# A change to a kernel

A Trainium2 kernel in raw Bass. Each change is traced through the code before it is run; then its result is given, and at the end why.

## The inputs

From the reference program:

~~~python
D_MODEL = 1024
BATCH = 1
SEQ = 256
DEPTH = 2
DEC_BATCH = 8
DEC_SEQ = 1
PAST_LEN = 2048
PAGE_SIZE = 128
D_MIX = D_MODEL
W_A = D_MIX // 2
RG_BLOCKS = 8
RG_BW = W_A // RG_BLOCKS
CONV_W = 4
RG_C = 8.0
W_B = D_MIX - W_A
HG_HEADS = 4
HG_DK = W_B // HG_HEADS
HG_DV = W_B // HG_HEADS
HK = HG_HEADS * HG_DK
HG_CHUNK = 64
D_IN = 2 * W_A + 2 * HK + 2 * W_B
D_FF = ((8 * D_MODEL // 3 + 255) // 256) * 256
N_EXPERTS = 8
TOP_K = 2
N_DENSE = (DEPTH + 1) // 2
N_MOE = DEPTH // 2
EPS = 1e-6
kernel_name = "hymba_style_rglru_hgrn2_moe_adaln_decode"
F32 = jnp.float32
_drawn_inputs = setup_inputs
def setup_inputs(seed: int = 0) -> dict:
    key = jax.random.key(seed)
    ks = iter(jax.random.split(key, 40))
    def nrm(shape, scale=1.0):
        return jax.random.normal(next(ks), shape, F32) * scale
    u = jax.random.uniform(next(ks), (DEPTH, W_A), F32, minval=0.9, maxval=0.999)
    s = u ** (1.0 / RG_C)
    rg_lambda = jnp.log(s) - jnp.log1p(-s)
    return {
        "x_prompt": nrm((BATCH, SEQ, D_MODEL)),
        "x_sample": nrm((DEC_BATCH, DEC_SEQ, D_MODEL)),
        "c_prompt": nrm((BATCH, D_MODEL)),
        "c_sample": nrm((DEC_BATCH, D_MODEL)),
        "state_rglru_h": nrm((DEPTH, DEC_BATCH, W_A)),
        "state_rglru_conv": nrm((DEPTH, DEC_BATCH, CONV_W - 1, W_A)),
        "state_hgrn": nrm((DEPTH, DEC_BATCH, HG_HEADS, HG_DK, HG_DV), 0.5),
        "mod_w": nrm((DEPTH, D_MODEL, 6 * D_MODEL), 0.5 * D_MODEL ** -0.5),
        "mod_b": nrm((DEPTH, 6 * D_MODEL), 0.02),
        "norm1_g": 1.0 + nrm((DEPTH, D_MODEL), 0.02),
        "norm2_g": 1.0 + nrm((DEPTH, D_MODEL), 0.02),
        "w_in": nrm((DEPTH, D_MODEL, D_IN), D_MODEL ** -0.5),
        "conv_w": nrm((DEPTH, CONV_W, W_A), CONV_W ** -0.5),
        "conv_b": nrm((DEPTH, W_A), 0.02),
        "rg_wa": nrm((DEPTH, RG_BLOCKS, RG_BW, RG_BW), RG_BW ** -0.5),
        "rg_ba": nrm((DEPTH, W_A), 0.02),
        "rg_wx": nrm((DEPTH, RG_BLOCKS, RG_BW, RG_BW), RG_BW ** -0.5),
        "rg_bx": nrm((DEPTH, W_A), 0.02),
        "rg_lambda": rg_lambda,
        "rg_out_g": 1.0 + nrm((DEPTH, W_A), 0.02),
        "hg_lb_logits": nrm((DEPTH, HK), 0.1),
        "hg_norm_g": 1.0 + nrm((DEPTH, W_B), 0.02),
        "w_out": nrm((DEPTH, D_MIX, D_MODEL), D_MIX ** -0.5),
        "ffn_w1": nrm((N_DENSE, D_MODEL, D_FF), D_MODEL ** -0.5),
        "ffn_w3": nrm((N_DENSE, D_MODEL, D_FF), D_MODEL ** -0.5),
        "ffn_w2": nrm((N_DENSE, D_FF, D_MODEL), D_FF ** -0.5),
        "router_w": nrm((N_MOE, D_MODEL, N_EXPERTS), D_MODEL ** -0.5),
        "moe_w1": nrm((N_MOE, N_EXPERTS, D_MODEL, D_FF), D_MODEL ** -0.5),
        "moe_w3": nrm((N_MOE, N_EXPERTS, D_MODEL, D_FF), D_MODEL ** -0.5),
        "moe_w2": nrm((N_MOE, N_EXPERTS, D_FF, D_MODEL), D_FF ** -0.5),
        "final_g": 1.0 + nrm((D_MODEL,), 0.02),
    }
def setup_inputs(seed=0):
    import zlib
    import numpy as np
    out = dict(_drawn_inputs(seed))
    spreads = {}
    factors = {'norm1_g': 2.754,
     'norm2_g': 4.389,
     'rg_ba': 8.0,
     'rg_bx': 6.847,
     'rg_out_g': 23.43,
     'hg_norm_g': 8.0,
     'final_g': 7.749}
    for name, (base, spread) in spreads.items():
        noise = np.random.default_rng([zlib.crc32(name.encode()), seed]).standard_normal(out[name].shape)
        drawn = base * np.exp(spread * noise) if base else spread * noise
        out[name] = __import__('jax').numpy.asarray(drawn.astype(out[name].dtype))
    for name, factor in factors.items():
        out[name] = (out[name] * factor).astype(out[name].dtype)
    return out
~~~

## The kernel

This version passes the check below. Parts that the changes do not touch are left out, as marked.

~~~python
import concourse.bass as bass
from concourse import mybir
from contextlib import ExitStack
D = 1024
T = 256
NS = 8
N = T + NS
P = 128
KC = D // P
L = 2
WA = 512
AC = WA // P
H = 4
U = 3072 // P
F = 2816
FC = F // P
NE = 8
CW = 4
EPS = 1e-6
COND = 1 + NS
STRIP = 32
LOT = 128
MAXLOTS = NE + 2 * N // (LOT + 1)
G = F // 256
R = 9
SLAB = 2048
LEVELS = 8
def trunk(nc, a, o):
    fp32 = mybir.dt.float32
    i32 = mybir.dt.int32
    u32 = mybir.dt.uint32
    ALU = mybir.AluOpType
    ACT = mybir.ActivationFunctionType
    AX = mybir.AxisListType
    ctx = ExitStack()
    with ctx:
        def sb(name, shape, dt=fp32):
            return ctx.enter_context(nc.sbuf_tensor(name, shape, dt))
# ... lines 39 to 44 stand in the diff
        hT = sb("hT", [P, KC, N])
        par_at = nc.sbuf_base
        par = sb("par", [P, 5 * P])
        modT = sb("modT", [P, L, 6 * KC, COND])
        u_at = nc.sbuf_base
        uT = sb("uT", [P, U * N])
        mixed = nc.sbuf_base
        AT = sb("AT", [P, 2, H, P])
        ATx = sb("ATx", [P, H, P])
        vtok = sb("vtok", [P, 2, H, P])
        S = sb("S", [P, NS * H, P])
        oT = sb("oT", [P, H, N])
        bT = sb("bT", [P, H, T])
        y_at = nc.sbuf_base
        assert 4 * 3 * SLAB <= y_at - mixed - 4 * H * (N + T)
        yT = sb("yT", [P, KC, N])
        kept = nc.sbuf_base
        xaP = sb("xaP", [P, AC, CW - 1 + T])
        gw = sb("gw", [P, 2, AC, P])
        mixed_end = nc.sbuf_base
        short = nc.sbuf_base
        ar = sb("ar", [P, 7 * H * N])
        mask = sb("mask", [P, LEVELS, P], mybir.dt.uint8)
        ident = sb("ident", [P, P])
        ones = sb("ones", [P, P])
        mean = {w: sb(f"mean{w}", [P, P]) for w in (D, WA, P)}
        before = sb("before", [P, P])
        rtr = sb("rtr", [P, KC, NE])
        rs = sb("rs", [P, N])
        modA = sb("modA", [P, KC, COND])
        cond_flat = sb("cond", [P, KC * COND + STRIP - COND])
        strips = sb("strips", [P, COND])
        picks = sb("picks", [P, 4 * COND])
        lb = sb("lb", [P, L, H])
        omlb = sb("omlb", [P, L, H])
        coef = sb("coef", [P, L, AC])
        sm = sb("sm", [P, 16, 16])
        iota = sb("iota", [P, P])
        outc = sb("outc", [P, 80])
        eps = sb("eps", [P, 1])
        ridx = sb("ridx", [P, 3, NE], u32)
        gsl = sb("gsl", [P, 3, 2])
        wts = sb("wts", [P, 3, 2])
        tab = sb("tab", [P, 8], i32)
        gain2 = sb("second_gain", [P, KC, COND])
        rtrA = sb("router_by_gain", [P, KC, NE])
        xsA = sb("samples_by_gain", [P, KC, NS])
        lgc = sb("logit_parts", [P, 28])
        beyond = sb("beyond_last_token", [P, 1])
        f32r = mybir.dt.float32r
        def split_at(name, n, offset, words):
            return [[nc.alloc_sbuf_tensor_at(f"{name}_{part}{i}", [P, words], f32r,
                                             offset=offset + 4 * words * (2 * i + x))
                     for i in range(n)] for x, part in enumerate(("hi", "lo"))]
# ... lines 99 to 104 stand in the diff
        rt_flat = nc.alloc_sbuf_tensor_at("routing", [P, 24 * 3 * NE], fp32, offset=mixed + 6 * 4 * SLAB)
        assert 6 * 4 * SLAB + 4 * 24 * 3 * NE <= mixed_end - mixed
        (aH,), (aL,) = split_at("act", 1, short, 512)
        yrows = nc.alloc_sbuf_tensor_at("y_rows", [P, D], fp32, offset=short + 4 * 1024)
        yH = nc.alloc_sbuf_tensor_at("y_hi", [P, D], f32r, offset=short + 4 * 1024)
        yL = nc.alloc_sbuf_tensor_at("y_lo", [P, D], f32r, offset=short + 4 * 4608)
        ygated = nc.alloc_sbuf_tensor_at("y_gated", [P, D], fp32, offset=short + 4 * 5632)
        placed = nc.alloc_sbuf_tensor_at("placed", [P, 3 * P], f32r, offset=short + 4 * 3840)
        slot_hit = nc.alloc_sbuf_tensor_at("slot_hit", [P, 2, 3, P], fp32, offset=short + 4 * 3072)
        lot_hit = nc.alloc_sbuf_tensor_at("lot_hit", [P, 3, 2, 2 * MAXLOTS], fp32, offset=short + 4 * 3840)
        passed = nc.alloc_sbuf_tensor_at("lots_passed", [P, 3, 2, MAXLOTS + 1], fp32, offset=short + 4 * 4000)
        own_lot = nc.alloc_sbuf_tensor_at("own_lot", [P, 3, 2, MAXLOTS], fp32, offset=short + 4 * 4096)
        zero_rows = nc.alloc_sbuf_tensor_at("zero_rows", [P, 512], fp32, offset=mixed + 4 * (4 * SLAB + KC * N))
        xr = nc.alloc_sbuf_tensor_at("x_rows", [P, 2, D], fp32, offset=u_at + 4 * 3072)
        x8 = nc.alloc_sbuf_tensor_at("x_sample_rows", [P, D], fp32, offset=h_at)
        gate_p = nc.alloc_sbuf_tensor_at("gate_row_spread", [P, D], fp32, offset=h_at + 4 * D)
        fg_row = nc.alloc_sbuf_tensor_at("final_gain_row", [P, D], fp32, offset=x_at + 4 * D)
        squared = [nc.alloc_sbuf_tensor_at(f"squared_rows{j}", [P, D], fp32, offset=u_at + 4 * D * j) for j in range(2)]
        gate_slot = nc.alloc_sbuf_tensor_at("gate_rows_slots", [P, D], fp32, offset=u_at + 8 * D)
        tb = nc.alloc_sbuf_tensor_at("lot_tables", [P, 96], fp32, offset=u_at + 4 * 6208)
        tbi = nc.alloc_sbuf_tensor_at("lot_indices", [P, 32], u32, offset=u_at + 4 * 6304)
        assert 4 * (4 * SLAB + KC * N) <= kept - mixed
        fhH, fhL, faH, faL = (nc.alloc_sbuf_tensor_at(name, [P, n, N], f32r, offset=at_) for name, n, at_ in (
            ("h_hi", KC, mixed + 16 * SLAB), ("h_lo", KC, h_at), ("ffn_act_hi", FC, u_at),
            ("ffn_act_lo", FC, short)))
        ps = [ctx.enter_context(nc.psum_tensor(f"ps{i}", [P, 512], fp32)) for i in range(8)]
# ... lines 131 to 134 left out
        modrow = hT[:, :, :].rearrange("p c n -> p (c n)")[:, 0:512].rearrange("p (i n) -> p i n", i=2)
# ... lines 136 to 176 left out
        IT = 4 * R
# ... lines 178 to 187 left out
        row_home = {"hT": modrow,
# ... lines 189 to 192 left out
        full = [sem(f"slot_full{i}") for i in range(R)]
        used = sem("slab_used")
# ... lines 195 to 211 left out
        s_hs = sem("h_samples_ready")
        s_h = sem("h_ready")
# ... lines 214 to 238 left out
        s_vp = sem("v_transposed")
        s_v = sem("vtok_ready")
        s_kx = sem("ke_exp")
        s_ke = sem("ke_ready")
        s_kp = sem("ke_transposed")
        s_keT = sem("keT_ready")
        s_sf = sem("final_state_psum")
        s_sfs = sem("final_state_ready")
        s_op = sem("o_psum")
        s_o = sem("o_evacuated")
        s_vb = sem("v_broadcast")
        s_vbd = sem("v_broadcast_used")
        s_vk = sem("v_times_k")
        s_qf = sem("sample_q_times_f")
        s_sr = sem("sample_rows_psum")
        s_sre = sem("sample_rows_copied")
        s_osp = sem("o_sample_psum")
        s_osd = sem("o_sample_ready")
        s_os = sem("o_squared")
        s_oms = sem("o_mean_square")
        s_ors = sem("o_rsqrt")
        s_y = sem("y_ready")
        s_wp = sem("w_out_psum")
        s_x1 = sem("residual_chunk")
        s_x = sem("x_updated")
# ... lines 264 to 269 stand in the diff
        s_fs = sem("ffn_silu")
        s_fa = sem("ffn_act")
        s_faH = sem("ffn_act_hi")
        s_faL = sem("ffn_act_lo")
        s_fx = sem("ffn_down_used")
        s_fd = sem("last_ffn_first_block")
        s_lg = sem("logits_psum")
        s_htp = sem("h2_transposed")
        s_htk = sem("h2_rows_ready")
        s_ra = sem("router_by_gain_ready")
        s_xsA = sem("samples_by_gain_ready")
        s_lgk = sem("logit_shift_psum")
        s_lgs = sem("logit_shift")
        s_h2z = sem("h2_sample_rows_cleared")
        s_red = sem("router_exp_in")
        s_re = sem("router_exp")
        s_msk = sem("choice_mask")
        s_rk = sem("ranks_psum")
        s_tab = sem("lot_table")
        s_sel = sem("lot_choice")
        s_pkT = sem("picked_rows_turned_psum")
        s_pkd = sem("picked_rows_landed")
        s_hst = sem("h2_rows_stored")
        s_tbl = sem("table_steps")
        s_xtp = sem("table_and_rows_psum")
# ... lines 295 to 341 left out
        def slots(eng, i):
            def at(t):
                s = t % R
                per = len(range(s, LS, R))
                eng.wait_ge(full[s], i * (16 * per) + 16 * (LOADS[s] + t // R + 1))
                return ring[:, s, :]
# ... lines 348 to 350 left out
        def _(sp):
            loads = iter(LOAD_ORDER)
            def load(src, key):
                assert next(loads) == key
                s, n, prev = SLOT[key]
                if prev is not None:
                    sp.wait_ge(used, USED[prev])
                w = src.shape[1] * src.shape[2]
                dst = ring[:, s, 0:w].rearrange("p (k n) -> p k n", k=src.shape[1])
                sp.dma_start(dst, src).then_inc(full[s], 16)
# ... lines 361 to 368 left out
            for j in range(EARLY_SLABS):
                load(a["w_in"][0, ORDER_SLABS[j]], ("w_in", 0, j))
# ... lines 371 to 383 left out
            for l in range(L):
                fours(BEFORE_IN[l])
                for j, g in enumerate(ORDER_SLABS):
                    if l or j >= EARLY_SLABS:
                        load(a["w_in"][l, g], ("w_in", l, j))
# ... lines 389 to 398 left out
            def lot_slabs(e, i, first_lot):
                last = [None] * R
                for t in range(LS):
                    last[t % R] = t
                cur = list(last)
                new = [False] * R
                for t, (kind, b, h) in enumerate(LOT_ORDER):
                    s = t % R
                    if new[s]:
                        sp.wait_ge(s_lo, i * LS + cur[s] + 1)
                    elif first_lot:
                        sp.wait_ge(used, USED[HELD[s]])
# ... lines 411 to 414 left out
                    dst = ring[:, s, :]
                    sp.dma_start(dst, src).then_inc(full[s], 16)
# ... lines 417 to 430 left out
        def _(pool):
# ... lines 432 to 458 left out
            pool.wait_ge(used, FFN)
# ... lines 460 to 500 left out
            for j in range(2):
                for t, rows in enumerate((xr[:, 0, :], xr[:, 1, :], x8[0:NS, :])):
# ... lines 503 to 515 left out
        def _(pe):
            uses = iter(USE_ORDER)
            mm = nc.tensor.matmul
            def slab():
                s, n, _ = SLOT[next(uses)]
                pe.wait_ge(full[s], 16 * n)
                return ring[:, s, :]
            def warm(count):
                for _ in range(count):
# ... lines 525 to 540 left out
            def project():
# ... lines 542 to 549 left out
                last.then_inc(used, 1)
                mods[0] += 1
            def early(pair, blocks):
                for j in blocks:
                    s, n, _ = SLOT["w_in", 0, j // 2]
                    pe.wait_ge(full[s], 16 * n)
                    w = ring[:, s, 0:SLAB].rearrange("p (k n) -> p k n", k=KC)
                    for k in (2 * pair, 2 * pair + 1):
                        pe.wait_ge(s_h, k + 1)
                        last = mm(ps[EARLY_BANKS[j]][:, 0:N], w[:, k, j % 2 * P:(j % 2 + 1) * P], hT[:, k, :],
                                  start=(k == 0), stop=(k == KC - 1))
                    if k == KC - 1:
                        last.then_inc(s_up if j % 2 == 0 else used, 1)
            begun_four = []
            def project_four(g, chunks=range(KC)):
                if chunks[0] == 0:
                    begun_four[:] = [slab()[:, 0:2048].rearrange("p (k n) -> p k n", k=KC) for _ in range(4)]
# ... lines 567 to 572 left out
                if k == KC - 1:
                    last.then_inc(used, 4)
# ... lines 575 to 619 left out
            for _ in range(EARLY_SLABS):
# ... lines 621 to 649 left out
            def shift_logits():
                pe.wait_ge(s_rtr, 16)
                pe.wait_ge(s_vk, NS * L)
                for k in range(KC):
                    last = mm(ps[LOGITS[2]][0:NE, SHIFT_AT:SHIFT_AT + COND], rtr[:, k, :], modT[:, 1, 3 * KC + k, :],
                              start=(k == 0), stop=(k == KC - 1))
                last.then_inc(s_lgk, 1)
            def chunk_logits(c):
                if c == 0:
                    pe.wait_ge(s_ra, 1)
                pe.wait_ge(s_x1, KC + c + 1)
                for t in range(2):
                    mm(ps[LOGITS[t]][:, 0:NE], xT[:, c, t * P:(t + 1) * P], rtrA[:, c, :],
                       start=(c == 0), stop=(c == KC - 1))
            def layer(l):
                for g in BEFORE_IN[l]:
                    project_four(g, range(FOUR_SPLIT, KC))
                begun = len(EARLY_BANKS) if l == 0 else 0
                for j in range(begun, U):
                    if j % 2 == 0:
                        w = slab()[:, 0:SLAB].rearrange("p (k n) -> p k n", k=KC)
                    if j == begun and begun:
                        pe.wait_ge(s_mod, 1)
                    if j >= 3:
                        pe.wait_ge(s_u, U * l + j - 2)
# ... lines 675 to 681 stand in the diff
                                  start=(k == 0), stop=(k == KC - 1))
                    last.then_inc(s_up if j % 2 == 0 else used, 1)
                    if j == 1:
                        for g in BEFORE_IN[l]:
                            turn_four(g)
                    if j - 1 in FOUR_AFTER[l]:
                        turn_four(FOUR_AFTER[l][j - 1])
                    if j == 11 and j in FOUR_AFTER[l]:
                        level(l, LEVEL_AFTER[j])
                        project_four(FOUR_AFTER[l][j])
                        continue
                    if j in FOUR_AFTER[l]:
                        pe.wait_ge(s_tg, 8 * (l + 1))
                        project_four(FOUR_AFTER[l][j])
                    if j == GATES_AFTER:
                        gates(l)
                    if j in LEVEL_AFTER:
                        level(l, LEVEL_AFTER[j])
                    if j in V_AFTER:
                        t = V_AFTER[j]
                        pe.wait_ge(s_u, U * l + 20)
                        pe.wait_ge(s_tg, 8 * (l + 1))
                        pe.wait_ge(s_v, 2 * l + t)
                        pe.wait_ge(s_mod, MODS_BEFORE_V[l])
                        for h in range(H):
# ... lines 707 to 790 left out
                for g in range(4):
                    w = slab()[:, 0:2048].rearrange("p (k n) -> p k n", k=KC)
                    for m in range(2):
# ... lines 794 to 803 left out
                        else:
                            last.then_inc(used, 1)
# ... lines 806 to 822 left out
            def products(out, x, xl, w, wl, start, stop):
                mm(out, x, w, start=start, stop=False)
                mm(out, x, wl, start=False, stop=False)
                return mm(out, xl, w, start=False, stop=stop)
            def dense():
                for d in range(FS):
                    slab()
                    pe.wait_ge(s_fwL, d + 1)
                    if d < 2 * G:
# ... lines 832 to 836 left out
                        w, wl = (y[d % 2][:, :].rearrange("p (k n) -> p k n", k=KC) for y in (wH, wL))
                        steps = [(k, m) for k in range(KC) for m in range(2)] if d == 0 else \
                            [(k, m) for m in range(2) for k in range(KC)]
                        for k, m in steps:
                            if d == 0 and m == 0:
                                pe.wait_ge(s_fhL, k + 2)
                            ms = slice(m * P, (m + 1) * P)
                            last = products(ps[g % 2 * 4 + x * 2 + m][:, 0:N], w[:, k, ms], wl[:, k, ms],
                                            fhH[:, k, :], fhL[:, k, :], k == 0, k == KC - 1)
                    else:
# ... lines 847 to 854 left out
                        w, wl = (y[d % 2][:, 0:(k1 - k0) * 256].rearrange("p (k n) -> p k n", k=k1 - k0)
                                 for y in (wH, wL))
                        for m in range(2):
                            ms = slice(m * P, (m + 1) * P)
                            if m and d == FS - 1:
                                last.then_inc(s_fd, 1)
                            for k in range(k0, k1):
                                last = products(ps[(q + 1) % 2 * 4 + m][:, 0:N], w[:, k - k0, ms],
                                                wl[:, k - k0, ms], faH[:, k, :], faL[:, k, :],
                                                k == 0, k == FC - 1)
                    last.then_inc(used, 1)
# ... lines 866 to 871 left out
            def keep_busy(bank, count):
                for _ in range(count):
                    mm(bank[:, 0:N], mean[D][:], xT[:, 0, :], start=True, stop=True)
            def turn_tokens(t, q, chunks=range(4)):
                for c in chunks:
                    pe.wait_ge(s_h, 2 * KC + 4 * q + c + 1)
                    last = nc.tensor.transpose(ps[2 + 2 * t + q][0:ROWS[t], c * P:(c + 1) * P],
                                               hT[:, 4 * q + c, t * P:t * P + ROWS[t]], ident[:])
                if c == 3:
                    last.then_inc(s_htp, 1)
            def route():
# ... lines 883 to 890 left out
                for t, at in enumerate(ROOT_AT):
# ... lines 892 to 922 left out
            def lot_table():
                pe.wait_ge(s_tbl, 1)
                for n, (t, j) in enumerate((t, j) for t in range(3) for j in range(2)):
# ... lines 926 to 939 left out
            def lot_products(i, first=False, final=False):
                for t, (kind, b, h) in enumerate(LOT_ORDER):
# ... lines 942 to 945 left out
                    if kind < 2:
                        if b >= 2 and h == 0:
                            pe.wait_ge(s_mua, i * NB + b - 1)
                        ks = SLAB // WIDE[b]
                        h_, l_ = (x[t % 3][:, :].rearrange("p (k n) -> p k n", k=ks) for x in (wH, wL))
                        for k in range(ks):
                            kk = h * ks + k
                            last = products(ps[2 * kind + b % 2][:, 0:WIDE[b]], hgH[:, kk, :], hgL[:, kk, :],
                                            h_[:, k, :], l_[:, k, :], kk == 0, kk == KC - 1)
                    else:
# ... lines 956 to 962 left out
                        for m, n in [(m, n) for n in range(2) for m in range(2)] if halves_last else \
# ... lines 964 to 966 left out
                            last = products(ps[4 + n][:, :], aH[:, js], aL[:, js],
# ... lines 968 to 971 left out
                    last.then_inc(used, 1)
# ... lines 973 to 1019 left out
        def _(act_):
# ... lines 1021 to 1035 left out
            def mod_row(count):
                for n in range(rowed[0], rowed[0] + count):
                    act_.wait_ge(used, USED["mod", MOD_ORDER[n]])
                    A(row_home["vtok"][:, n % 2, :], mod_rows(n), ACT.Copy).then_inc(s_mev, 1)
                rowed[0] += count
            def copy_rows(groups):
                for g in groups:
                    act_.wait_ge(used, USED["mod", FIRST + 4 * g + 3])
                    A(four_row(g), four_rows, ACT.Copy).then_inc(s_mev, 4)
            act_.wait_ge(s_dve0, 1)
            A(sm[:, 1, 0:8], sm[:, 0, 0:8], ACT.Exp, scale=-1.0)
            A(sm[:, 3, 0:8], sm[:, 2, 0:8], ACT.Exp).then_inc(s_act0, 1)
            act_.wait_ge(s_xT, 16)
            for c in range(KC):
                A(squares[0][:, c, :], xT[:, c, :], ACT.Square).then_inc(s_sq, 1)
            nc.scalar.preload_act_table_set(LN_EXP)
            mod_row(2)
            act_.wait_ge(s_ms, 1)
            rsqrt(rs[:, :], ps[NORM_BANK[0]][:, 0:N]).then_inc(s_rs, 1)
            def square(n, c):
                A(squares[n][:, c, :], xT[:, c, :], ACT.Square).then_inc(s_sq, 1)
            def add_shift(l, which, chunks=range(KC)):
                for c in chunks:
                    act_.wait_ge(s_hm, KC * (2 * l + which) + c + 1)
                    A(hT[:, c, 0:T], hT[:, c, 0:T], ACT.Identity, bias=modT[:, l, 3 * which * KC + c, 0:1])\
                        .then_inc(s_h, 1)
            add_shift(0, 0, (0, 1))
            mod_row(3)
            add_shift(0, 0, (2, 3))
# ... lines 1065 to 1077 stand in the diff
                def level_exp(v):
                    act_.wait_ge(s_ld, LEVELS * l + v)
                    A(LD[v % 2], LD[v % 2], ACT.Exp).then_inc(s_le, 1)
                for j in range(U):
                    grp, m = ORDER[j // 4], j % 4
                    bank = ps[EARLY_BANKS[j] if l == 0 and j < len(EARLY_BANKS) else U_BANKS[j % 3]]
                    if j % 2 == 0:
                        act_.wait_ge(s_up, (U // 2) * l + j // 2 + 1)
                    else:
                        act_.wait_ge(used, USED["w_in", l, j // 2])
                    if grp == 0:
                        ch(A(u[:, m, T:N], bank[:, T:N], ACT.Copy))
                        A(xaP[:, m, CW - 1:], bank[:, 0:T], ACT.Copy).then_inc(s_u, 1)
                    else:
# ... lines 1092 to 1097 stand in the diff
                        nc.scalar.preload_act_table_set("natural_log")
                    if j == 6:
                        act_.wait_ge(s_f, l + 1)
                        A(oT[:, :, 0:T], oT[:, :, 0:T], ACT.Ln)
                        A(bT[:, :, :], bT[:, :, :], ACT.Ln, scale=2.0 ** 66).then_inc(s_lnf, 1)
                        nc.scalar.preload_act_table_set("exp_and_others")
                    if j == 4 and l == 0:
                        gate_weights(0)
                    if j == 7:
                        act_.wait_ge(s_u, U * l + 8)
                        A(g2, QB, ACT.Tanh, scale=0.5).then_inc(s_tq, 1)
                    if j == 8:
                        act_.dma_start(S[:, :, :], a["state_hgrn"][l])\
                            .then_inc(s_S, 16)
                    if j == GATES_AFTER:
                        for i in range(8):
                            act_.wait_ge(s_gp, 8 * l + i + 1)
                            c, w = divmod(i, 2)
                            bias = sm[:, 4 + w, AC * l + c:AC * l + c + 1]
                            A((rg, ig)[w][:, c, :], ps[GATE_BANKS[i % 3]][:, 0:N], ACT.Tanh, bias=bias,
                              scale=0.5).then_inc(s_tg, 1)
                    if j == GATES_AFTER + 1:
                        act_.wait_ge(s_rdy, l + 1)
                        for c in range(AC):
                            A(mu[:, c, :], rg[:, c, :], ACT.Tanh, scale=coef[:, l, c:c + 1])
# ... lines 1123 to 1135 left out
                    if j in V_AFTER:
                        t = V_AFTER[j]
                        act_.wait_ge(s_vp, 2 * l + t + 1)
                        A(vtok[:, t, :, :], ps[7][:, :].rearrange("p (h e) -> p h e", h=H), ACT.Copy)\
# ... lines 1140 to 1150 left out
                ch(A(keT[:, 0], ps[4][:, :].rearrange("p (h e) -> p h e", h=H), ACT.Copy))
                A(keT[:, 1], ps[5][:, :].rearrange("p (h e) -> p h e", h=H), ACT.Copy).then_inc(s_keT, 1)
# ... lines 1153 to 1155 left out
                for r in range(2):
                    act_.wait_ge(s_sr, 2 * l + r + 1)
                    A(orow[:, r], ps[2 + r][:, :], ACT.Copy).then_inc(s_sre, 1)
                act_.wait_ge(s_sf, l + 1)
                A(sfin, ps[5][:, :], ACT.Copy).then_inc(s_sfs, 1)
                act_.wait_ge(s_op, l + 1)
                act_.wait_ge(s_gb, l + 1)
                A(oT[:, 0:2, 0:T], ps[0][:, :].rearrange("p (h t) -> p h t", h=2), ACT.Copy)
                ch(A(oT[:, 2:4, 0:T], ps[1][:, :].rearrange("p (h t) -> p h t", h=2), ACT.Copy))
                def scale_v(b):
# ... lines 1166 to 1168 left out
                    for h in range(H):
                        ins = A(vbk[b % 2][:, h, :], ps[5 - b % 2][:, h * P:(h + 1) * P], ACT.Copy,
# ... lines 1171 to 1222 left out
            def ffn_slab(d):
                s_, loads, width = FFN_SLOT[d]
                act_.wait_ge(full[s_], 16 * loads)
                if d >= 2:
                    act_.wait_ge(used, FFN + d - 1)
                A(wH[d % 2][:, 0:width], ring[:, s_, 0:width], ACT.Copy).then_inc(s_fwH, 1)
            layer(0)
            act_.wait_ge(s_hs, 1)
            A(fhH[:, :, T:N], hT[:, :, T:N], ACT.Copy).then_inc(s_fhH, 1)
            for c in range(KC):
                act_.wait_ge(s_hm, KC + c + 1)
                A(fhH[:, c, 0:T], hT[:, c, 0:T], ACT.Identity, bias=modT[:, 0, 3 * KC + c, 0:1]).then_inc(s_fhH, 1)
            copy_rows(BEFORE_FFN)
            for d in range(2, FS):
# ... lines 1237 to 1251 left out
                if d % 2 == 0 and 4 <= d <= 2 * G + 2:
                    g = d // 2 - 2
                    for m in range(2):
                        act_.wait_ge(s_fa, 2 * g + m + 1)
                        A(faH[:, 2 * g + m, :], fac[m], ACT.Copy).then_inc(s_faH, 1)
# ... lines 1257 to 1271 left out
            for n in range(6):
                q, t = divmod(n, 3)
                act_.wait_ge(s_htp, n + 1)
                A(h2R[0:ROWS[t], t, q * 512:(q + 1) * 512], ps[2 + 2 * t + q][0:ROWS[t], :], ACT.Copy).then_inc(s_htk, 1)
# ... lines 1276 to 1284 left out
            def rows_out(n):
# ... lines 1286 to 1288 left out
                A(dst[:, q * 512:(q + 1) * 512], ps[7][0:dst.shape[0], :], ACT.Copy).then_inc(s_xtr, 1)
            def lot_act(i, first, constant=True, final=False):
                slot = slots(act_, i)
                for t in range(first, LS):
                    w = slot(t)
                    act_.wait_ge(used, i * LS + SLABS + t - 2)
# ... lines 1295 to 1306 left out
                    if t in FORM_AT:
                        b = FORM_AT[t]
                        act_.wait_ge(used, i * LS + SLABS + LAST_SLAB[0, b] + 1)
# ... lines 1310 to 1345 left out
            for n, t in enumerate(FINAL_ORDER):
# ... lines 1347 to 1354 left out
            A(xr[:, 1, 0:512], xr[:, 1, 0:512], ACT.Copy, scale=rs_row[:, 1:2]).then_inc(s_fr, 1)
            act_.wait_ge(s_xg, 2)
            A(x8[0:NS, :], x8[0:NS, :], ACT.Copy, scale=rs_row[0:NS, 2:3]).then_inc(s_fr, 1)
# ... lines 1358 to 1366 left out
        def _(dve):
# ... lines 1368 to 1388 left out
            ch(tt(sm[:, 2, 0:4], l0, sm[:, 6, 0:4], ALU.subtract))
            tt(sm[:, 2, 4:8], l1, sm[:, 6, 0:4], ALU.subtract).then_inc(s_dve0, 1)
# ... lines 1391 to 1403 left out
            def first_modulate(c0, c1):
                c = slice(c0, c1)
                hs = hT[:, c, T:N]
# ... lines 1407 to 1413 left out
                for k in range(c0, c1):
                    stt(hT[:, k, 0:T], xT[:, k, 0:T], modA[:, k, 0:1], rs[:, 0:T], ALU.mult, ALU.mult).then_inc(s_hm, 1)
# ... lines 1416 to 1459 left out
            def low_part(c):
                dve.wait_ge(s_fhH, c + 2)
                stt(fhL[:, c, 0:T], hT[:, c, 0:T], modT[:, 0, 3 * KC + c, 0:1], fhH[:, c, 0:T].bitcast(fp32),
                    ALU.add, ALU.subtract).then_inc(s_fhL, 1)
            def modulate(l, which, gcol, feed=False):
                sc = modT[:, l, (3 * which + 1) * KC:(3 * which + 2) * KC, :]
                shf = modT[:, l, 3 * which * KC:(3 * which + 1) * KC, :]
                dve.wait_ge(s_mod, MODS_NEEDED[l][which])
                ch(stt(modA[:, :, :], sc, 1.0, wide(par[:, gcol + KC * l:gcol + KC * (l + 1)], COND),
                       ALU.add, ALU.mult))
                dve.wait_ge(s_rs, 3 * l + (1 if which == 0 else 3))
                hs = hT[:, :, T:N]
                ch(tt(hs, xT[:, :, T:N], rs[:, T:N].unsqueeze(1).broadcast_to([P, KC, NS]), ALU.mult))
                ch(tt(hs, hs, modA[:, :, 1:COND], ALU.mult))
                tt(hs, hs, shf[:, :, 1:COND], ALU.add).then_inc(s_hs, 1)
                dve.wait_ge(s_hs, 2 * l + which)
                for c in range(KC):
                    stt(hT[:, c, 0:T], xT[:, c, 0:T], modA[:, c, 0:1], rs[:, 0:T], ALU.mult, ALU.mult)\
                        .then_inc(s_hm, 1)
                    if feed and c == 1:
                        dve.wait_ge(s_fhH, 1)
                        tt(fhL[:, :, T:N], hT[:, :, T:N], fhH[:, :, T:N].bitcast(fp32), ALU.subtract)\
                            .then_inc(s_fhL, 1)
                    if feed and c >= 2:
                        low_part(c - 2)
            def residual(l, part, c, bank):
                gate = modT[:, l, (3 * part + 2) * KC + c, :]
                tmp = sm[:, 11, c % 2 * NS:(c % 2 + 1) * NS]
                tt(tmp, bank[:, T:N], gate[:, 1:COND], ALU.mult).then_inc(c_dve, 1)
                ch.n += 1
# ... lines 1490 to 1502 stand in the diff
                for h in range(H):
                    ins = ts(FB[:, h, :], FB[:, h, :], omlb[:, l, h:h + 1], lb[:, l, h:h + 1], ALU.mult, ALU.add)
                ch(ins)
                V.tensor_copy(fs, FB[:, :, T:N])
                ch(ts(oT[:, :, 0:T], FB[:, :, 0:T], 2.0 ** -60, None, ALU.max))
                ts(bT[:, :, :], FB[:, :, 0:T], 2.0 ** -60, None, ALU.min).then_inc(s_f, 1)
                ch(V.memset(AT[:, :, :, :], 0.0))
                dve.wait_ge(s_lnf, l + 1)
                ch(stt(oT[:, :, 0:T], bT[:, :, :], LN64, oT[:, :, 0:T], ALU.subtract, ALU.add))
                ch(ts(FB, FB, -1.0, 1.0, ALU.mult, ALU.add))
                for h in range(H):
                    ins = V.tensor_tensor_scan(bT[:, h, :], ones[:, 0:1].broadcast_to([P, T]), oT[:, h, 0:T],
# ... lines 1515 to 1520 stand in the diff
                    d4 = LD[v % 2].rearrange("p (n two i) -> p n two i", two=2, i=h2)
                    mid = b4[:, :, 0, h2 - 1:h2]
                    n = b4.shape[1]
                    midb = mid.broadcast_to([P, n, h2])
                    ch(tt(d4[:, :, 1, :], b4[:, :, 1, :], midb, ALU.subtract))
                    tt(d4[:, :, 0, :], midb, b4[:, :, 0, :], ALU.subtract).then_inc(s_ld, 1)
                def take(v):
                    dve.wait_ge(s_lp, (LEVELS + 1) * l + v + 1)
                    if l or v:
                        dve.wait_ge(s_lc, (LEVELS + 1) * l + v)
                    if v == LEVELS:
                        V.tensor_copy(ATx[:, :, :], ps[2][:, :].rearrange("p (h t) -> p h t", h=H))\
                            .then_inc(s_lc, 1)
                        return
                    for t in range(2):
                        ins = V.copy_predicated(AT[:, t], mask[:, v, :].unsqueeze(1).broadcast_to([P, H, P]),
                                                ps[2 + 2 * (v % 2) + t][:, :].rearrange("p (h t) -> p h t", h=H))
                    ins.then_inc(s_lc, 1)
                def level(v):
                    if v < LEVELS:
                        dve.wait_ge(s_lw, (LEVELS + 1) * l + v)
                        diff(v + 1)
                    h2 = 1 << (v - 1)
                    dve.wait_ge(s_le, LEVELS * l + v)
# ... lines 1545 to 1678 left out
                for c in range(KC):
# ... lines 1680 to 1693 left out
                    else:
                        dve.wait_ge(used, W_OUT[l] + c // 2 + 1)
# ... lines 1696 to 1708 left out
            def ffn_slab(d):
                s_, _, width = FFN_SLOT[d]
                dve.wait_ge(s_fwH, d + 1)
                tt(wL[d % 2][:, 0:width], ring[:, s_, 0:width], wH[d % 2][:, 0:width].bitcast(fp32),
                   ALU.subtract).then_inc(s_fwL, 1)
            def ffn_residual(q):
                for c in (2 * q, 2 * q + 1):
                    if q == 3 and c == 2 * q:
                        dve.wait_ge(s_fd, 1)
                    else:
                        dve.wait_ge(used, FFN + 2 * G + 3 * q + 3)
# ... lines 1720 to 1729 left out
            for d in range(2, FS):
                ffn_slab(d)
                if d % 2 and d <= 2 * G + 1:
                    g = d // 2 - 1
                    dve.wait_ge(used, FFN + 2 * g + 2)
# ... lines 1735 to 1739 left out
                if d % 2 == 0 and 4 <= d <= 2 * G + 2:
                    g = d // 2 - 2
                    for m in range(2):
                        dve.wait_ge(s_faH, 2 * g + m + 1)
                        tt(faL[:, 2 * g + m, :], fac[m], faH[:, 2 * g + m, :].bitcast(fp32), ALU.subtract)\
# ... lines 1745 to 1758 left out
            def split_lot_slab(i, t):
                w = slots(dve, i)(t)
                dve.wait_ge(s_hi, i * LS + t + 1)
                tt(wL[t % 3][:, :], w, wH[t % 3][:, :].bitcast(fp32), ALU.subtract).then_inc(s_lo, 1)
            def scale_chunks(chunks):
                for c in chunks:
                    stt(hT[:, c, 0:T], xT[:, c, 0:T], gain2[:, c, 0:1], rs[:, 0:T], ALU.mult, ALU.mult)\
# ... lines 1766 to 1769 left out
            hs = hT[:, :, T:N]
            ch(tt(hs, xsA[:, :, :], rs[:, T:N].unsqueeze(1).broadcast_to([P, KC, NS]), ALU.mult))
            tt(hs, hs, modT[:, 1, 3 * KC:4 * KC, 1:COND], ALU.add).then_inc(s_hs, 1)
            dve.wait_ge(s_hs, 2 * L - 1)
# ... lines 1774 to 1793 left out
            tt(rt[:, 19, :, 0], TOP[:, :, 1], TOP[:, :, 0], ALU.subtract).then_inc(s_red, 1)
# ... lines 1795 to 1807 left out
            ch(tt(OFF, OFF, EXT, ALU.subtract))
            ch(stt(T2, OFF, float(NE - 1), io8, ALU.add, ALU.subtract))
# ... lines 1810 to 1814 left out
            def gathered(n, q):
                dve.wait_ge(s_hgH, n * 2 + q + 1)
                ks = slice(4 * q, 4 * q + 4)
                tt(hgL[:, ks, :], ps[6 + q][:, :].rearrange("p (c j) -> p c j", c=4),
                   hgH[:, ks, :].bitcast(fp32), ALU.subtract).then_inc(s_hgL, 1)
# ... lines 1820 to 1826 left out
            def table(step):
                if step == 0:
# ... lines 1829 to 1835 left out
                    ch(tt(own_lot[:, :, :, :], passed[:, :, :, 0:MAXLOTS], passed[:, :, :, 1:], ALU.subtract))
# ... lines 1837 to 1872 left out
            def outputs(n):
                dve.wait_ge(used, n * LS + SLABS)
                dve.wait_ge(s_gsl, n * 16)
                dve.wait_ge(s_yst, n * 16)
                for m in range(2):
                    ms = slice(m * 512, (m + 1) * 512)
                    stt(yrows[:, ms], ps[4 + m][:, :], lot_wt, gate_slot[:, ms], ALU.mult, ALU.mult).then_inc(s_yt, 1)
            def lot_dve(i, first, final=False):
                for t in range(first, LS):
# ... lines 1882 to 1886 left out
                    if t in FORM_AT:
                        b = FORM_AT[t]
                        dve.wait_ge(s_mus, i * NB + b + 1)
                        dve.wait_ge(used, i * LS + SLABS + LAST_SLAB[1, b] + 1)
# ... lines 1891 to 1896 left out
                    if t in DOWN_AT:
                        b = DOWN_AT[t]
                        dve.wait_ge(s_aH, i * NB + b + 1)
                        tt(aL[:, 0:WIDE[b]], TURNED[b][:, 0:WIDE[b]], aH[:, 0:WIDE[b]].bitcast(fp32),
                           ALU.subtract).then_inc(s_aL, 1)
# ... lines 1902 to 1916 left out
            for m in range(2):
                ms = slice(m * 512, (m + 1) * 512)
                if m:
                    dve.wait_ge(used, final_lot * LS + LS + SLABS)
                stt(ygated[:, ms], ps[4 + m][:, :], lot_wt, gate_slot[:, ms], ALU.mult, ALU.mult).then_inc(s_yg, 1)
            for m in range(2):
                ms = slice(m * 512, (m + 1) * 512)
                dve.wait_ge(s_yh, m + 1)
                tt(yL[:, ms], ygated[:, ms], yH[:, ms].bitcast(fp32), ALU.subtract).then_inc(s_yl, 1)
            out_rows = (xr[:, 0], xr[:, 1], x8[0:NS])
            for q in range(2):
                qs = slice(q * 512, (q + 1) * 512)
                for n, t in enumerate(FINAL_ORDER):
# ... lines 1930 to 1960 left out
ROW_HOME = ("vtok", "vtok", "hT", "hT", "hT", "ar", "ar", "vtok", "vtok", "hT")
# ... lines 1962 to 1968 left out
U_BANKS = (0, 1, 6)
# ... lines 1970 to 1981 left out
def _orders():
# ... lines 1983 to 1985 left out
    early = [("w_in", 0, j) for j in range(EARLY_SLABS)]
    load = use[0:2] + early + use[2:]
    for l in range(L):
        mixer = mods(BEFORE_IN[l])
        for j in range(12):
            mixer += [("w_in", l, j)] + (mods((FOUR_AFTER[l][2 * j + 1],)) if 2 * j + 1 in FOUR_AFTER[l] else [])
        mixer += mods(AT_STATE[l] + AT_SQUARES[l] + AT_ROOTS[l]) + [("w_out", l, g) for g in range(4)]
        load += [key for key in mixer if key not in early]
        use += mixer
        if l == 0:
            ffn = [("ffn", d) for d in range(FS)]
            load += ffn[0:2] + mods(BEFORE_FFN) + ffn[2:]
            use += mods(BEFORE_FFN) + ffn
    return load, use
LOAD_ORDER, USE_ORDER = _orders()
USED = {key: n + 1 for n, key in enumerate(USE_ORDER)}
SLABS = len(USE_ORDER)
SLOT = {key: (n % R, n // R + 1, LOAD_ORDER[n - R] if n >= R else None) for n, key in enumerate(LOAD_ORDER)}
HELD = {n % R: LOAD_ORDER[n] for n in range(SLABS - R, SLABS)}
LOADS = [len(range(s, SLABS, R)) for s in range(R)]
W_OUT = tuple(USED["w_out", l, 0] - 1 for l in range(L))
FFN = USED["ffn", 0] - 1
FFN_SLOT = [SLOT["ffn", d][0:2] + (SLAB if d < 2 * G else 256 * (DOWN[(d - 2 * G) % 3][1] - DOWN[(d - 2 * G) % 3][0]),)
            for d in range(FS)]
ROWS = (P, P, NS)
LOGITS = (6, 7, 4)
FOUR_SPLIT = 4
SHIFT_AFTER = 5
SHIFT_AT, PROMPT_AT, SAMPLE_AT = 64, 34, 43
ROOT_AT = (32, 33, 42)
EARLY_TURNS = 3
# ... lines 2017 to 2022 stand in the diff
    order = []
    for b in range(NB):
        order += [(kind, b, h) for kind in range(2) for h in range(WIDE[b] * KC // SLAB)]
        if b:
            order += [(2, b - 1, h) for h in range(WIDE[b - 1] // 256)]
    return tuple(order + [(2, NB - 1, h) for h in range(WIDE[-1] // 256)])
LOT_ORDER = _lot_order()
assert len(LOT_ORDER) == 3 * G
LAST_SLAB = {(kind, b): t for t, (kind, b, _) in enumerate(LOT_ORDER)}
FORM_AT = {LAST_SLAB[1, b] + (2 if b < NB - 1 else 1): b for b in range(NB)}
TURN_AT = dict(FORM_AT)
TABLE_AT = {3: 0, 5: 1, 10: 2, 12: 3, 13: 4, 15: 5, 17: 6, 19: 7}
TABLE_TURN = 7
ROWS_AT = {11 + 2 * n: n for n in range(8)}
PLACE_AT = 16
FINAL_ORDER = (2, 0, 1)
FINAL_BANK = ((0, 1), (2, 3), (6, 7))
DOWN_AT = {min(t + 2, 3 * G - 1): b for t, b in TURN_AT.items()}
_OUTS = [("y_prompt", (1, T, D)), ("y_sample", (NS, 1, D)), ("conv_kept", (L, NS, CW - 2, WA)),
         ("vectors", (L, P, 80)), ("new_S_prompt", (L, P, H, P)), ("new_S_sample", (L, P, NS * H, P))]
def _slabs(np, w, width):
    lead, k, n = w.shape[:-2], w.shape[-2] // P, w.shape[-1] // width
    z = w.reshape(-1, k, P, n, width).transpose(0, 3, 2, 1, 4)
    return np.ascontiguousarray(z).reshape(lead + (n, P, k, width))
def _columns(np, x):
    return x.reshape(-1, P).T
def _laid_out(np, x):
    def lot_slabs(w):
        wide = _slabs(np, w[0, :, :, 0:512 * (F // 512)], 512).reshape(NE, F // 512, P, 2, SLAB).transpose(0, 1, 3, 2, 4)
        rest = _slabs(np, w[0, :, :, 512 * (F // 512):], F % 512)
        return np.concatenate([wide.reshape(NE, 2 * (F // 512), P, SLAB), rest.reshape(NE, 1, P, SLAB)], 1)
# ... lines 2054 to 2065 left out
    for i, name in enumerate(("rg_wa", "rg_wx")):
# ... lines 2067 to 2071 left out
    return {
# ... lines 2073 to 2080 left out
        "w_in": _slabs(np, x["w_in"], 256),
# ... lines 2082 to 2087 left out
        "moe_w2": x["moe_w2"][0].reshape(NE, G, 2, P, D).transpose(0, 1, 3, 2, 4).reshape(NE, G, P, SLAB),
# ... lines 2089 to 2110 left out
~~~

## The check

Each version is built for the chip and then run in the instruction-level simulator with its race detector on. The run must end, and the outputs must be finite and agree with the reference within bounds. A version can fail by a data race, a semaphore race, a deadlock, NaN or inf, wrong values, a read of memory that it has not written, or a refusal by the build. The simulator fills memory that was never written with NaN and refuses most reads of bytes that still belong to an earlier tile.

## Change 1, to the kernel above

~~~diff
--- before.py
+++ after.py
@@ -39,6 +39,7 @@
         def sem(name):
             return ctx.enter_context(nc.semaphore(name))
         ring = sb("ring", [P, R, SLAB])
+        ring_at = nc.sbuf_base - 4 * R * SLAB
         x_at = nc.sbuf_base
         xT = sb("xT", [P, KC, N])
         h_at = nc.sbuf_base
@@ -99,6 +100,11 @@
         assert 6 * 4 * SLAB <= mixed_end - mixed
         wH, wL = split_at("slab", 3, mixed, SLAB)
         (hH,), (hL,) = split_at("tokens", 1, short + 4 * 4608, 1024)
+        inL = nc.alloc_sbuf_tensor_at("in_slab_lo", [P, R, SLAB], f32r, offset=ring_at)
+        inH = [nc.alloc_sbuf_tensor_at(f"in_slab_hi{n}", [P, SLAB], f32r, offset=mixed + 4 * at_)
+               for n, at_ in enumerate((0, 2560, 2560 + SLAB))]
+        hinH = nc.alloc_sbuf_tensor_at("in_h_hi", [P, KC, N], f32r, offset=y_at)
+        hinL = nc.alloc_sbuf_tensor_at("in_h_lo", [P, KC, N], f32r, offset=short)
         h2R = nc.alloc_sbuf_tensor_at("h2_rows", [P, 3, D], fp32, offset=u_at)
         picked = nc.alloc_sbuf_tensor_at("picked_rows", [P, D], fp32, offset=u_at + 4 * 5184)
         sel = nc.alloc_sbuf_tensor_at("chosen", [P, 3, LOT], fp32, offset=short + 4 * 3072)
@@ -264,6 +270,10 @@
         s_oc = sem("vector_outputs")
         s_vec = sem("vector_outputs_stored")
         s_fhH = sem("h_hi")
+        s_ihH = sem("in_h_hi_ready")
+        s_ihL = sem("in_h_lo_ready")
+        s_iwH = sem("in_slab_hi_ready")
+        s_iwL = sem("in_slab_lo_ready")
         s_fhL = sem("h_lo")
         s_fwH = sem("ffn_slab_hi")
         s_fwL = sem("ffn_slab_lo")
@@ -675,7 +685,17 @@
                     elif j == 2:
                         pe.wait_ge(s_mod, MODS_BEFORE_IN[l])
                     ms = slice(j % 2 * P, (j % 2 + 1) * P)
-                    for k in range(KC):
+                    split = l and j // 2 in IN_SPLIT
+                    if split:
+                        n = j // 2 - IN_SPLIT[0]
+                        pe.wait_ge(s_ihL, 1)
+                        pe.wait_ge(s_iwL, n + 1)
+                        wh = inH[n][:, :].rearrange("p (k n) -> p k n", k=KC)
+                        wl = inL[:, SLOT["w_in", 1, j // 2][0], :].rearrange("p (k n) -> p k n", k=KC)
+                        for k in range(KC):
+                            last = products(ps[U_BANKS[j % 3]][:, 0:N], wh[:, k, ms], wl[:, k, ms],
+                                            hinH[:, k, :], hinL[:, k, :], k == 0, k == KC - 1)
+                    for k in () if split else range(KC):
                         if j == 0:
                             pe.wait_ge(s_h, KC * l + k + 1)
                         last = mm(ps[U_BANKS[j % 3]][:, 0:N], w[:, k, ms], hT[:, k, :],
@@ -1065,13 +1085,22 @@
             mod_row(3)
             add_shift(0, 0, (4, 5))
             add_shift(0, 0, (6, 7))
+            def in_slab_high(n):
+                s_, loads, _ = SLOT["w_in", 1, IN_SPLIT[n]]
+                act_.wait_ge(full[s_], 16 * loads)
+                A(inH[n][:, :], ring[:, s_, :], ACT.Copy).then_inc(s_iwH, 1)
             def layer(l):
                 if l:
                     act_.wait_ge(s_ms, 3 * l + 1)
                     rsqrt(rs[:, :], ps[NORM_BANK[2 * l]][:, 0:N]).then_inc(s_rs, 1)
                 if l:
+                    in_slab_high(0)
                     add_shift(l, 0)
                 copy_rows(BEFORE_IN[l])
+                if l:
+                    act_.wait_ge(s_hs, 2 * l + 1)
+                    act_.wait_ge(s_h, KC * (l + 1))
+                    A(hinH[:, :, :], hT[:, :, :], ACT.Copy).then_inc(s_ihH, 1)
                 def store_states(l, i):
                     act_.dma_start(o["new_S_sample"][l, :, 2 * i * H:(2 * i + 2) * H, :],
                                    S[:, 2 * i * H:(2 * i + 2) * H, :]).then_inc(s_st if i < 2 else s_st2, 16)
@@ -1092,6 +1121,8 @@
                         A(u[:, 4 * grp + m, :], bank[:, 0:N], ACT.Copy).then_inc(s_u, 1)
                     if j in FOUR_AFTER[l]:
                         copy_rows((FOUR_AFTER[l][j],))
+                    if l and j in IN_HIGH_AFTER:
+                        in_slab_high(IN_HIGH_AFTER[j])
                     if j == 3:
                         act_.wait_ge(s_u, U * l + 4)
                         A(FB, FB, ACT.Exp, scale=-1.0).then_inc(s_fe, 1)
@@ -1490,13 +1521,23 @@
                 stt(xT[:, c, 0:T], bank[:, 0:T], gate[:, 0:1], xT[:, c, 0:T], ALU.mult, ALU.add)
                 dve.wait_ge(c_dve, ch.n)
                 return tt(xT[:, c, T:N], xT[:, c, T:N], tmp, ALU.add)
+            def in_slab_low(n):
+                s_ = SLOT["w_in", 1, IN_SPLIT[n]][0]
+                dve.wait_ge(s_iwH, n + 1)
+                tt(inL[:, s_, :], ring[:, s_, :], inH[n][:, :].bitcast(fp32), ALU.subtract).then_inc(s_iwL, 1)
             def layer(l):
                 if l:
                     modulate(l, 0, G1)
+                    in_slab_low(0)
+                    dve.wait_ge(s_ihH, 1)
+                    tt(hinL[:, :, :], hT[:, :, :], hinH[:, :, :].bitcast(fp32), ALU.subtract).then_inc(s_ihL, 1)
                 if BEFORE_IN[l]:
                     dve.wait_ge(s_mtr, FIRST + 4 * BEFORE_IN[l][-1] + 4)
                 for g in BEFORE_IN[l]:
                     mod_four(g)
+                if l:
+                    in_slab_low(1)
+                    in_slab_low(2)
                 dve.wait_ge(s_fe, l + 1)
                 ch(ts(FB, FB, 1.0, None, ALU.add))
                 ch(V.reciprocal(FB, FB))
@@ -1515,6 +1556,8 @@
                                                0.0, ALU.mult, ALU.add)
                 ins.then_inc(s_b, 1)
                 dve.wait_ge(s_b, l + 1)
+                if l:
+                    dve.wait_ge(used, USED["w_in", 1, IN_SPLIT[-1]])
                 def diff(v):
                     h2 = 1 << (v - 1)
                     b4 = bT[:, :, :].rearrange("p h (n two i) -> p (h n) two i", two=2, i=h2)
@@ -2017,6 +2060,8 @@
 EARLY_SCALED = 3
 WARM = (6, 3)
 BUSY = (1, 4)
+IN_SPLIT = (1, 2, 3)
+IN_HIGH_AFTER = {0: 1, 2: 2}
 WIDE = (512,) * (F // 512) + (F % 512,)
 NB = len(WIDE)
 def _lot_order():
~~~

### Trace

1. The diff, hunk by hunk.
 - `ring_at`: byte offset of `ring`, 4·9·2048 bytes below the base after it.
 - Aliases: `inL` over the ring; `inH[0..2]` at words 0, 2560 and 4608 from `mixed`; `hinH` at `y_at`; `hinL` at `short`.
 - Four semaphores: `s_ihH`, `s_ihL`, `s_iwH`, `s_iwL`.
 - PE: in layer 1, blocks j = 2..7 use `products` over the split slabs.
 - ACT: `in_slab_high(n)`; call 0 before `add_shift`; a wait on `s_hs` and one on `s_h`, then the `hinH` copy; calls 1 and 2 after j = 0 and j = 2.
 - DVE: `in_slab_low(n)`, the `hinL` subtract, and a wait on `used` before the level differences.
 - Constants `IN_SPLIT = (1, 2, 3)` and `IN_HIGH_AFTER = {0: 1, 2: 2}`.

2. Layout in words from `mixed`: AT 0–1024, ATx to 1536, vtok to 2560, S to 6656, oT to 7712, bT to 8736, yT to 10848. `inH[0]` covers 0–2048 (AT, ATx, half of vtok). `inH[1]` is 2560–4608 and `inH[2]` 4608–6656, both exactly inside S. `hinH` has 8·264 = 2112 words, exactly yT. `hinL` has 2112 words at the head of `ar`, which holds 7392. Nothing runs out of bounds, and no space is added.

3. Is the ring offset right? `nc.sbuf_base` is read directly after `ring`, whose partition size is 4·R·SLAB = 73728 bytes, already a multiple of 32. `inL[:, s]` therefore coincides with `ring[:, s]`.

4. Are the operands legal? `products(out, x, xl, w, wl, ...)` is called with `wh, wl, hinH, hinL`, so all three matmuls pair f32r with f32r. Output width is 264 fp32, within the 512 of one bank. ACT writes the high parts and DVE the low ones, all in SBUF. The subtract onto the ring reads and writes the same element positions, and its output does not partially overlap its input.

5. Slab handshakes. ACT waits `full[s_]` at `16 * loads`, reads the ring and increments `s_iwH`. DVE waits `s_iwH >= n + 1` before overwriting the same slot. PE waits `s_iwL >= n + 1`, with n = j//2 − 1: 0 for j = 2, 3; 1 for 4, 5; 2 for 6, 7. The loader refills only after `used` reaches `USED[prev]`, which the odd block's last matmul supplies. This chain orders ACT read, DVE write, PE read and refill.

6. Old readers of the mixed region. `in_slab_high(0)` stands after `rsqrt`, behind `s_ms >= 4`. That mean depends on the residual, and the last residual depends on the last dense products. TensorE matmuls complete in program order, so the FFN's reads of `wH` and `wL` have ended. The new load of S at j = 8 waits `s_up >= 12 + 5`, raised after block 8, hence after the last read of `inH[2]` in block 7.

7. Now the activation copy itself:
 `act_.wait_ge(s_hs, 2 * l + 1)`
 `act_.wait_ge(s_h, KC * (l + 1))`
 With l = 1 these ask for `s_hs >= 3` and `s_h >= 16`. `add_shift(0, 0, ...)` gives 8 and `add_shift(1, 0)` gives 8 more, so `s_h` reaches 16 just before this point. The second wait is met.

8. Can `s_hs` be 3 here? Count its increments. `modulate(l, which, ...)` ends its sample part with `tt(hs, hs, shf...).then_inc(s_hs, 1)` and then waits `dve.wait_ge(s_hs, 2 * l + which)`. For the dense FFN's input (l = 0, which = 1) the wait is 1. For layer 1's mixer (l = 1, which = 0) it is 2. For the MoE input the code has its own `tt(hs, hs, modT...).then_inc(s_hs, 1)` followed by `dve.wait_ge(s_hs, 2 * L - 1)`, which is 3. These self-waits guard the completion of the instruction just issued, so the sequence is 1, 2, 3.

9. Might the first mixer's `first_modulate` add one increment, making layer 1's value 3? Part of its body (1407–1413) is left out. The printed waits speak against it. ACT after `layer(0)` does `act_.wait_ge(s_hs, 1)` and then reads `hT[:, :, T:N]` into `fhH`. If `first_modulate` had already raised the count to 1, that wait would pass before the second modulation wrote those columns, a race in passing code. The self-wait of 1 in `modulate(0, 1)` and the final 3 would be equally void. So `first_modulate` contributes none, and after `modulate(1, 0)` the value is 2.

10. Who gives the third increment? It is the DVE instruction for the MoE input, after DVE's whole `layer(1)`. DVE's order in `layer(1)` is `modulate(1, 0, G1)`, `in_slab_low(0)`, then `dve.wait_ge(s_ihH, 1)`. `s_ihH` is incremented only by the copy that ACT issues after its `s_hs >= 3` wait. ACT's queue is FIFO and its waits block later work.

11. Follow the rest. `in_slab_low(0)` has its `s_iwH >= 1`, because call 0 precedes the bad wait. DVE stops at `s_ihH >= 1`. PE runs j = 0 and 1 with `hT`, may stop already at `MODS_BEFORE_IN`, and otherwise stops at `pe.wait_ge(s_ihL, 1)` for j = 2. ACT holds at `s_hs` = 2. The loader soon waits on `used`. The cycle is ACT → DVE's third `s_hs` → `s_ihH` → ACT, and no other printed instruction increments `s_hs`.

12. Remaining places. Does `hinL` touch a pending modulation row? `copy_rows(BEFORE_IN[l])` may store into the "ar" home, and PE's `turn_four` reads it after j = 1, while DVE would write `hinL` without waiting on `s_mtr`. The home's offset and the contents of `BEFORE_IN` are left out, so this stays open. It lies behind the blocked wait in any case, as DVE never reaches the `hinL` subtract.

13. The added `used` wait before `diff` asks for slab 3's count, supplied by PE after block 7. DVE reaches it after `s_b`, and blocks up to 7 need nothing of DVE that comes later. By itself it closes.

14. Weighing. The slab chain, the layout and the operands hold. The sample-column wait asks for 3 where layer 1's modulation leaves 2, and the third increment sits behind the very copy that waits. That is met on every schedule, before the possible overlap of `hinL` with a row home. The forecast is a hang at the start of layer 1, with ACT on `s_hs`, DVE on `s_ihH`, and PE on `s_ihL` or an earlier wait fed by them.

Verdict before the run: it deadlocks (chance of passing: 4 in 100).

### Result

The version deadlocked.

~~~text
DeadlockException: Deadlock detected!
simulate(): machine quiescent with 7 timeline(s) still parked — deadlock:
  Core 0: DVE waits for ACT, ACT waits for DVE.
  The program has branches, so an instruction said to be still to come may never run.
  Core 0: DVE is stuck at I-9574 (TensorTensor, kernel.py:1533): in_h_hi_ready (Sem182) is 0 and must be >= 1. ACT I-6882 (Activation, kernel.py:1103) would add 1, but comes 1 instruction after I-6881, where ACT is stuck.
  Core 0: ACT is stuck at I-6881 (EventSemaphore, just before kernel.py:1103): h_samples_ready (Sem127) is 2 and must be >= 3. DVE I-9996 (TensorTensor, kernel.py:1815) would add 1, but comes 289 instructions after I-9574, where DVE is stuck.
  Core 0: PL is stuck at I-829 (Iota, kernel.py:472): y_ready (Sem175) is 1 and must be >= 2. DVE I-9877 (TensorTensor, kernel.py:1704) would add 1, but comes 206 instructions after I-9574, where DVE is stuck.
  Core 0: SP is stuck at I-281 (DMACopy, kernel.py:370): slab_used (Sem109) is 87 and must be >= 88. PE I-3727 (Matmult, kernel.py:846) would add 1, but comes 49 instructions after I-3676, where PE is stuck; 116 more instructions would add to it.
  Core 0: PE is stuck at I-3676 (EventSemaphore, just before kernel.py:844): in_h_lo_ready (Sem183) is 0 and must be >= 1. DVE I-9574 (TensorTensor, kernel.py:1533) would add 1, but DVE is stuck at it.
~~~

## Trying a fix

Steps 8 to 11 found it: `h_samples_ready` is 2, the added wait asks 3, and the third increment (I-9996) stands behind DVE's wait for `in_h_hi_ready`. The count needed is `2 * l`. Step 12's open hazard also needs `hinL` held back until `s_mtr` shows the "ar" row turned.

~~~diff
--- before.py
+++ after.py
@@ -1099,5 +1099,5 @@
                 copy_rows(BEFORE_IN[l])
                 if l:
-                    act_.wait_ge(s_hs, 2 * l + 1)
+                    act_.wait_ge(s_hs, 2 * l)
                     act_.wait_ge(s_h, KC * (l + 1))
                     A(hinH[:, :, :], hT[:, :, :], ACT.Copy).then_inc(s_ihH, 1)
@@ -1530,8 +1530,9 @@
                     modulate(l, 0, G1)
                     in_slab_low(0)
+                if BEFORE_IN[l]:
+                    dve.wait_ge(s_mtr, FIRST + 4 * BEFORE_IN[l][-1] + 4)
+                if l:
                     dve.wait_ge(s_ihH, 1)
                     tt(hinL[:, :, :], hT[:, :, :], hinH[:, :, :].bitcast(fp32), ALU.subtract).then_inc(s_ihL, 1)
-                if BEFORE_IN[l]:
-                    dve.wait_ge(s_mtr, FIRST + 4 * BEFORE_IN[l][-1] + 4)
                 for g in BEFORE_IN[l]:
                     mod_four(g)
~~~

In layer 1 `s_hs` reaches 2 when the sample columns are written, so the `hinH` copy runs and releases DVE. The moved `s_mtr` wait needs only PE's turn after block 1, which uses `hT` and no split operand, so it should close no new cycle. The risk is a hidden overlap of `hinH`, `hinL` or `inH` with a left-out alias in the mixer; the printed handshakes cover the known regions. Chance of passing: 80 in 100.

The patched version passed the check.

The pass confirms that a target of `2 * l` frees the cycle. The patched version was not run on a chip. The first hunk cures the fault. The second adds order that no run showed to be needed, and gives up the overlap of the `hinL` subtract with PE's turning of the row. "also needs `hinL` held back" is a guess at left-out lines: step 12 left the overlap open.

## Why change 1 failed

The deciding rule comes from the code: each wait needs an increment not queued behind its own result.

Before the change, ACT's layer 1 had no printed wait on `s_hs`. It waits on `s_hm`, which DVE raises in `modulate` only after its own wait for the sample columns.

On a chip the same counts would hang; the Trainium skill's page on debugging hangs lists unsatisfiable waits as a cause. Not run.

The trace in hindsight. Steps 7 to 11 decided it, and they hold.

Step 9 inferred that the partly hidden `first_modulate` adds nothing to `s_hs`; the printed value 2 confirms it. Step 11 left open whether PE would stop earlier at `MODS_BEFORE_IN`; it stopped at `s_ihL`, as 0 against 1. The loader's hold on `used` is confirmed too, at 87 against 88.

Step 12's doubt, `hinL` over a row home in "ar", rested on left-out lines and stays open. The failing run never executed the subtract, and the patched version runs it only after the `s_mtr` wait, so neither run shows whether the two overlap. Step 13's `used` wait also stands in the patched version, which did not hang on it.

To carry over. When a new wait reuses an existing counting semaphore, list every increment in order and compare the target with the producer's own wait on it. Then check that the increment needed does not stand behind a wait on what the new waiter will signal.
